# A change to a kernel

A Trainium2 kernel in Tile. Each change is traced through the code before it is run; then its result is given, and at the end why.

## The inputs

From the reference program:

~~~python
D_MODEL = 1024
BATCH = 1
SEQ = 256
DEPTH = 1
CHUNK = 64
CONV_K = 4
GDN_HEADS = D_MODEL // 128
GDN_DK = 128
GDN_DV = 128
GDN_QK = GDN_HEADS * GDN_DK
GDN_V = GDN_HEADS * GDN_DV
GDN_CONV_CH = 2 * GDN_QK + GDN_V
SSD_P = 64
SSD_HEADS = D_MODEL // SSD_P
SSD_G = 2
SSD_N = 128
SSD_INNER = SSD_HEADS * SSD_P
SSD_BC = SSD_G * SSD_N
SSD_CONV_CH = SSD_INNER + 2 * SSD_BC
MIX_WIDTH = GDN_V + SSD_INNER
IN_WIDTH = GDN_CONV_CH + GDN_V + 2 * GDN_HEADS + SSD_INNER + SSD_CONV_CH + SSD_HEADS
N_EXPERTS = 32
TOP_K = 4
D_FF = D_MODEL
SWIGLU_ALPHA = 1.702
SWIGLU_LIMIT = 7.0
EXPERT_BLOCK = 128
EPS = 1e-6
kernel_name = "hybrid_gdn_ssd_moe_adaln_block"
_first_inputs = setup_inputs
_narrow_inputs = setup_inputs
~~~

The reference program's inputs, by name, type and shape:

~~~text
x: float32 [1, 256, 1024]
c: float32 [1, 1024]
ada_w: float32 [1, 1024, 6144]
ada_b: float32 [1, 6144]
norm1_g: float32 [1, 1024]
norm2_g: float32 [1, 1024]
w_in: float32 [1, 1024, 6688]
gdn_conv_w: float32 [1, 4, 3072]
gdn_a_log: float32 [1, 8]
gdn_dt_bias: float32 [1, 8]
gdn_norm_g: float32 [1, 128]
ssd_conv_w: float32 [1, 4, 1536]
ssd_conv_b: float32 [1, 1536]
ssd_a_log: float32 [1, 16]
ssd_dt_bias: float32 [1, 16]
ssd_d: float32 [1, 16]
ssd_norm_g: float32 [1, 1024]
w_out: float32 [1, 2048, 1024]
router_w: float32 [1, 1024, 32]
router_b: float32 [1, 32]
moe_w_gu: float32 [1, 32, 1024, 2048]
moe_b_gu: float32 [1, 32, 2048]
moe_w_down: float32 [1, 32, 1024, 1024]
moe_b_down: float32 [1, 32, 1024]
final_g: float32 [1024]
~~~

## The kernel

This version passes the check below. Parts that the changes do not touch are left out, as marked.

~~~python
from contextlib import ExitStack
import concourse.bass as bass
import concourse.tile as tile
from concourse import mybir
from concourse._compat import with_exitstack
import concourse._compat as _compat
def _warn_once_fixed(msg, *args, **kwargs):
    pass
_compat.warn_once_per_call_stack = _warn_once_fixed
_compat.log.warn_once_per_call_stack = _warn_once_fixed
try:
    import concourse.bass as _b
    _b.log.warn_once_per_call_stack = _warn_once_fixed
except Exception:
    pass
FT = mybir.dt.float32
I32 = mybir.dt.int32
BF = mybir.dt.bfloat16
FR = mybir.dt.float32r
AF = mybir.ActivationFunctionType
OP = mybir.AluOpType
PSUM = bass.MemoryType.PSUM
AX = mybir.AxisListType
D = 1024
KT = D // 128
SEQ = 256
NH = 8
NS = 16
NE = 32
EPS = 1e-6
CAP = 64
RING = 5
RING2 = 12
@with_exitstack
def trunk_kernel(ctx: ExitStack, tc: tile.TileContext, x, c, ada_w, ada_b, norm1_g, norm2_g, w_in,
# ... lines 36 to 39 left out
    V, S, T, G = nc.vector, nc.scalar, nc.tensor, nc.gpsimd
    dbg = dbg or {}
    def dump(name, ap):
        if name in dbg:
            nc.gpsimd.dma_start(dbg[name], ap)
    const = ctx.enter_context(tc.tile_pool(name="const", bufs=1))
    ring = ctx.enter_context(tc.tile_pool(name="ring", bufs=RING))
    front = ExitStack()
    gd = front.enter_context(tc.tile_pool(name="gdn", bufs=1))
    fr = front.enter_context(tc.tile_pool(name="front", bufs=1))
    ps = front.enter_context(tc.tile_pool(name="psum", bufs=1, space=PSUM))
    def load(src, shape, pool=ring, rows=128):
        w = pool.tile([128, 2048], FT, name="w", tag="w")
        n = 1
        for s in shape:
            n *= s
        v = w[:, :n]
        if len(shape) == 2:
            v = v.rearrange("p (a b) -> p a b", a=shape[0])
        nc.sync.dma_start(v[:rows], src)
        return v
    def pmm():
        return ps.tile([128, 512], FT, name="mm", tag="mm", bufs=2)
    def pg():
        return ps.tile([128, 512], FT, name="g", tag="g", bufs=4)
    def piv():
        return ps.tile([128, 2, 512], FT, name="iv", tag="iv", bufs=1)
    def ts(t):
        return slice(t * 128, t * 128 + 128)
    crows = const.tile([8, 128], FT)
    nc.sync.dma_start(crows, c.rearrange("o (a p) -> (o a) p", p=128))
    ROW = {}
    def load_rows(tile_, col0, queue, what):
        r = 0
        for name, ap, n in what:
            queue.dma_start(tile_[r:r + n], ap.rearrange("o (a p) -> (o a) p", p=128))
            ROW[name] = col0 + r
            r += n
    rows = const.tile([56, 128], FT)
    load_rows(rows, 0, nc.sync, (("n1", norm1_g, 8), ("ab", ada_b, 48)))
    xt = const.tile([128, 2, D], FT)
    nc.scalar.dma_start(xt, x.rearrange("b (t p) d -> p (b t) d", p=128))
    ada_src = ada_w.rearrange("o (k p) n -> p (o k) n", p=128)
    win_src = w_in.rearrange("o (k p) n -> p (o k) n", p=128)
    wout_src = w_out.rearrange("o (k p) n -> p (o k) n", p=128)
    scratch = fr.tile([128, 2048], FT, name="scratch", tag="xT")
    taken = [0]
    def tmp(n, dt=FT):
        taken[0] += n
        v = scratch[:, taken[0] - n:taken[0]]
        return v if dt is FT else v.bitcast(dt)
    ji = tmp(128, I32)
    G.iota(ji, pattern=[[1, 128]], base=0, channel_multiplier=-1)
# ... lines 93 to 96 left out
    rows2 = const.tile([48, 128], FT)
    load_rows(rows2, 64, nc.gpsimd, (("n2", norm2_g, 8), ("scb", ssd_conv_b, 12), ("sng", ssd_norm_g, 8),
                                     ("gng", gdn_norm_g, 1), ("fg", final_g.rearrange("(o d) -> o d", o=1), 8)))
    wbd = const.tile([128, KT, 32], FT)
    nc.gpsimd.dma_start(wbd[:, :, 0:16], w_in[:, :, 4096:4112].rearrange("o (k p) n -> p (o k) n", p=128))
    nc.gpsimd.dma_start(wbd[:, :, 16:32], w_in[:, :, 6672:6688].rearrange("o (k p) n -> p (o k) n", p=128))
    prow = const.tile([1, 96], FT)
    r0 = 0
    PR = {}
# ... lines 106 to 114 left out
    rw = const.tile([128, KT, NE], FT)
    nc.gpsimd.dma_start(rw, router_w.rearrange("o (k p) e -> p (o k) e", p=128))
    ident = const.tile([128, 128], FT)
    V.tensor_scalar(ident, ji, 0.0, None, op0=OP.is_equal)
    incl = const.tile([128, 128], FT)
    V.tensor_scalar(incl, ji, 0.0, None, op0=OP.is_ge)
    after = const.tile([128, 128], FT)
    V.tensor_scalar(after, ji, 0.0, None, op0=OP.is_lt)
    before = const.tile([128, 128], FT)
    V.tensor_scalar(before, ji, 0.0, None, op0=OP.is_gt)
    ones = const.tile([128, 128], FT)
    V.memset(ones, 1.0)
    half = const.tile([128, 2, 128], FT)
# ... lines 128 to 130 left out
    colc = const.tile([128, 4], FT)
# ... lines 132 to 135 left out
    quarter = const.tile([128, 128], FT)
# ... lines 137 to 140 left out
    V.tensor_scalar(s64, pcol_i, 63, None, op0=OP.bitwise_and)
    x64 = tmp(64, I32)
    V.tensor_tensor(x64, l64, s64, op=OP.bitwise_xor)
    l64f = const.tile([128, 64], FT)
# ... lines 145 to 149 left out
    incl64 = const.tile([128, 64], FT)
    V.tensor_tensor(incl64, l64f, s64f, op=OP.is_ge)
    id64 = const.tile([128, 64], FT)
    V.tensor_tensor(id64, l64f, s64f, op=OP.is_equal)
    lt64 = tmp(64)
    V.tensor_tensor(lt64, l64f, s64f, op=OP.is_lt)
    after_b = const.tile([128, 128], FT)
# ... lines 157 to 161 left out
    for b in (1, 2, 4, 8, 16, 32):
        V.tensor_scalar(lvl, x64f, float(b), None, op0=OP.is_ge)
        m = const.tile([128, 64], FT, name=f"mls{b}")
        V.scalar_tensor_tensor(m, x64f, float(2 * b), lvl, op0=OP.is_lt, op1=OP.mult)
        mls[b] = m
        if b == 1:
            m1sl = const.tile([128, 64], FT)
            V.tensor_tensor(m1sl, m, incl64, op=OP.mult)
        V.tensor_tensor(m, m, lt64, op=OP.mult)
    def rsqrt(v, shape, pool, name):
        y = pool.tile(shape, FT, name=name + "y")
        t = pool.tile(shape, FT, name=name + "t")
        yi = y.bitcast(I32)
        V.tensor_scalar(yi, v.bitcast(I32), 1, None, op0=OP.logical_shift_right)
        V.tensor_scalar(yi, yi, -1.0, float(0x5F3759DF), op0=OP.mult, op1=OP.add)
        for it in range(3):
            V.tensor_tensor(t, y, y, op=OP.mult)
            V.scalar_tensor_tensor(t, t, -0.5, v, op0=OP.mult, op1=OP.mult)
            V.scalar_tensor_tensor(y, t, 1.5, y, op0=OP.add, op1=OP.mult)
        return y
    cact = const.tile([128, KT], FT)
    cth = const.tile([128, KT], FT)
# ... lines 184 to 187 left out
    V.tensor_scalar(cact, cact, 0.5, None, op0=OP.mult)
    cols = const.tile([128, 128], FT)
    def to_cols(r, n, c0):
        p = pg()
        T.transpose(p[:, :n], r[:n], ident[:n, :n])
        V.tensor_copy(cols[:, c0:c0 + n], p[:, :n])
    to_cols(rows, 56, 0)
    def col(name, n):
        return cols[:, ROW[name]:ROW[name] + n]
    def row_bcast(p, r, n, start):
        src, r = (rows2[:37], r - 64) if r >= 64 else (rows[:56], r)
        m = src.shape[0]
        for i in range(n):
            T.matmul(p[:, ts(i)], ident[:m, r + i:r + i + 1].to_broadcast([m, 128]), src,
                     start=start, stop=start or i == n - 1)
    A1 = const.tile([128, KT], FT)
    sh1 = const.tile([128, KT], FT)
    A2 = const.tile([128, KT], FT)
    sh2 = const.tile([128, KT], FT)
    g1b = const.tile([128, D], FT)
    g2b = const.tile([128, D], FT)
    units, issued, done, oacc = [], [0], [0], []
    class Job:
        def __init__(self, unit, i):
            self.unit, self.i = unit, i
        def split(self):
            u, i = self.unit, self.i
            w = u.half(i)
            self.wh = fr.tile([128, 1024], FR, name="wh", bufs=2)
            S.activation(u.shaped(self.wh), w, AF.Copy)
            self.wl = fr.tile([128, 1024], FR, name="wl", bufs=2)
# ... lines 219 to 222 left out
            if i:
                u.w = None
                issue(u.n + 1 + RING)
        def mm(self, part):
            self.unit.mm(self, part)
        def post(self):
            self.unit.post(self)
    class Win:
        def __init__(self, c0, *use):
            self.c0, self.use = c0, use
            self.jobs = [Job(self, i) for i in range(2)]
        def load(self):
            self.w = load(win_src[:, :, self.c0:self.c0 + 256], [KT, 256])
        def half(self, i):
            return self.w[:, :, ts(i)]
        def shaped(self, v):
            return v.rearrange("p (k m) -> p k m", k=KT)
        def mm(self, job, part):
            wh, wl = self.shaped(job.wh), self.shaped(job.wl)
            if part == 0:
                job.p = pmm()[:, :SEQ]
            for k in range(part * KT // 2, (part + 1) * KT // 2):
                for j, (a, b) in enumerate(((wh, 0), (wh, 1), (wl, 0))):
                    T.matmul(job.p, a[:, k], hs[:, b, k], start=(k == 0 and j == 0), stop=(k == KT - 1 and j == 2))
        def post(self, job):
            self.use[job.i](job.p)
    class Ada:
        def __init__(self, c0, finish):
            self.c0, self.finish = c0, finish
            self.jobs = []
        def load(self):
            self.w = load(ada_src[:, :, self.c0:self.c0 + 256], [KT, 256])
        def run(self, tensor=True):
            a = self.a = fr.tile([128, 256], FT, name="adas", bufs=2)
# ... lines 257 to 270 left out
            issue(self.n + 1 + RING)
    def ada_cols(u, dst):
        p = pg()
        for i in range(2):
            T.matmul(p[:, i:i + 1], u.a[:, ts(i)], u.over[:, 0:1], start=True, stop=True)
        V.tensor_tensor(dst, p[:, 0:2], col("ab", 48)[:, u.c0 // 128:u.c0 // 128 + 2], op=OP.add)
    def ada_rows(u, dst):
        p = pg()
        T.matmul(p[:, :256], u.over, u.a, start=True, stop=False)
        row_bcast(p, ROW["ab"] + u.c0 // 128, 2, False)
        S.activation(dst, p[:, :256], AF.Copy)
    class Wout:
        def __init__(self, nn, kp):
            self.nn, self.kp = nn, kp
            self.jobs = [Job(self, i) for i in range(2)]
        def load(self):
            self.w = load(wout_src[:, 4 * self.kp:4 * self.kp + 4, self.nn * 512:self.nn * 512 + 512], [4, 512])
        def half(self, i):
            return self.w[:, 2 * i:2 * i + 2]
        def shaped(self, v):
            return v.rearrange("p (k m) -> p k m", k=2)
        def mm(self, job, part):
            wh, wl = self.shaped(job.wh), self.shaped(job.wl)
            k = 4 * self.kp + 2 * job.i + part
# ... lines 295 to 305 left out
        def post(self, job):
            if self.kp == 3 and job.i == 1:
                residual(self.nn)
    def issue(n):
        while issued[0] < min(n, len(units)):
            units[issued[0]].load()
            issued[0] += 1
    def fill():
# ... lines 314 to 338 left out
        todo()
    def finish_ada(kind, c0, dst):
        u = Ada(c0, None)
        u.finish = lambda: kind(u, dst)
        return u
# ... lines 344 to 351 left out
    def conv(p, wc, bias, dst):
        acc = fr.tile([128, SEQ], FT, name="cacc", tag="cacc", bufs=2)
        S.activation(acc, p, AF.Identity, bias=(0.0 if bias is None else bias), scale=wc(3))
        for s in (1, 2, 3):
            V.scalar_tensor_tensor(acc[:, s:], p[:, :SEQ - s], wc(3 - s), acc[:, s:], op0=OP.mult, op1=OP.add)
        th = fr.tile([128, SEQ], FT, name="cth", bufs=2)
        S.activation(th, acc, AF.Tanh)
        if len(dst.shape) == 3:
            th, acc = (v.rearrange("p (c l) -> p c l", l=64) for v in (th, acc))
        V.scalar_tensor_tensor(dst, th, 1.0, acc, op0=OP.add, op1=OP.mult)
    def gate2(p, dst):
        th = fr.tile([128, SEQ], FT, name="cth", bufs=2)
        S.activation(th, p, AF.Tanh, scale=0.5)
        if len(dst.shape) == 3:
            th, p = (v.rearrange("p (c l) -> p c l", l=64) for v in (th, p))
        V.scalar_tensor_tensor(dst, th, 1.0, p, op0=OP.add, op1=OP.mult)
    held = {}
    def hold(key, make):
        if key not in held:
            held[key] = make()
        return held[key]
    def pair_tile(pr, name):
        return hold((pr, name), lambda: gd.tile([128, 4, 2, 64], FT, name=name, bufs=2))
    def gdn_win(pr, kind):
        base = {"kT": 1024, "qT": 0, "vT": 2048, "zp": 3072}[kind]
        def use(hp):
            ct = (base + 256 * pr) // 128 + hp
            def f(p):
                dst = pair_tile(pr, kind)[:, :, hp]
                if kind == "zp":
                    gate2(p, dst)
                else:
                    conv(p, lambda j: cwg[:, j * 24 + ct:j * 24 + ct + 1], None, dst)
            return f
        return Win(base + 256 * pr, use(0), use(1))
    def ssd_win(c0, dst):
        def use(i):
            ct = (c0 - 5136) // 128 + i
            return lambda p: conv(p, lambda j: cws[:, j * 12 + ct:j * 12 + ct + 1], cbs[:, ct:ct + 1], dst(i))
        return Win(c0, use(0), use(1))
    def ssd_gate(qd):
        def use(i):
            return lambda p: gate2(p, hold(("zs", qd), lambda: gd.tile(
                [128, 2, SEQ], FT, name=f"zs{qd}", tag=("zp", "vT", "kT", "qT")[qd], bufs=2))[:, i])
        return Win(4112 + 256 * qd, use(0), use(1))
    def xT_(i):
        return hold("xT", lambda: fr.tile([128, 8, SEQ], FT, name="xT", tag="xT"))[:, i]
    BC = fr.tile([128, 4, SEQ], FT, name="BC")
# ... lines 400 to 414 left out
    y16 = fr.tile([128, 2, 2, D], FT, name="xhT", tag="y16")
    xh = y16[:, 0]
    hT = y16[:, 1].rearrange("p t d -> p (t d)").rearrange("p (k m) -> p k m", k=KT)
    ss1 = const.tile([128, 2], FT)
# ... lines 419 to 425 left out
    hs = fr.tile([128, 2, KT, SEQ], FR, name="hs", tag="h16")
# ... lines 427 to 446 left out
    cwg = const.tile([128, 96], FT)
# ... lines 448 to 450 left out
    cws = const.tile([128, 48], FT)
# ... lines 452 to 454 left out
    cbs = const.tile([128, 12], FT)
    V.tensor_scalar(cbs, col("scb", 12), 0.5, None, op0=OP.mult)
    gng = const.tile([128, 1], FT)
    V.tensor_scalar(gng, col("gng", 1), 0.5, None, op0=OP.mult)
    sng = const.tile([128, 8], FT)
    V.tensor_scalar(sng, col("sng", 8), 0.5, None, op0=OP.mult)
    pb = const.tile([128, 96], FT)
    p = pg()
    T.matmul(p[:, :96], ones[0:1, :], prow, start=True, stop=True)
    V.tensor_copy(pb, p[:, :96])
    def halves(dst, src):
        sv = src.rearrange("p (i h) -> p i h", h=2)
        V.tensor_copy(dst[0:64], sv[0:64, :, 0])
        V.tensor_copy(dst[64:128], sv[64:128, :, 1])
    alh = const.tile([128, 4], FT)
    halves(alh, pb[:, PR["al"]])
    dbh = const.tile([128, 4], FT)
    halves(dbh, pb[:, PR["db"]])
    dcol = const.tile([128, 8], FT)
    halves(dcol, pb[:, PR["sd"]])
    nal = const.tile([128, 4], FT)
    S.activation(nal, alh, AF.Exp)
    V.tensor_scalar(nal, nal, -1.0, None, op0=OP.mult)
    nals = const.tile([128, 16], FT)
    S.activation(nals, pb[:, PR["sal"]], AF.Exp)
    V.tensor_scalar(nals, nals, -1.0, None, op0=OP.mult)
    wbh = fr.tile([128, 2, KT, 32], FR, name="wbh", tag="cacc", bufs=2)
# ... lines 482 to 487 left out
    bd = fr.tile([32, 4, 2, 64], FT, name="bd", tag="otmp", bufs=2)
# ... lines 489 to 493 left out
    sp = const.tile([128, 48], FT)
    beta = const.tile([128, 4, 4], FT)
# ... lines 496 to 505 left out
    S.activation(beta, beta, AF.Exp, scale=-1.0)
    V.tensor_scalar(beta, beta, 1.0, None, op0=OP.add)
    V.reciprocal(beta, beta)
    ab_ = const.tile([128, 48], FT)
    V.scalar_tensor_tensor(ab_, sp, -1.0, sp, op0=OP.mult, op1=OP.max)
    ee = const.tile([128, 48], FT)
    S.activation(ee, ab_, AF.Exp, scale=-1.0)
    s1 = const.tile([128, 48], FT)
    V.tensor_scalar(s1, ee, 2.0, None, op0=OP.add)
    V.reciprocal(s1, s1)
    V.tensor_tensor(s1, s1, ee, op=OP.mult)
    s2 = const.tile([128, 48], FT)
    V.tensor_tensor(s2, s1, s1, op=OP.mult)
    pl = const.tile([128, 48], FT)
# ... lines 520 to 522 left out
    V.scalar_tensor_tensor(pl, pl, 2.0, s1, op0=OP.add, op1=OP.mult)
    V.scalar_tensor_tensor(sp, sp, 0.0, pl, op0=OP.max, op1=OP.add)
    gg = const.tile([128, 4, 4], FT)
# ... lines 526 to 528 left out
    sa = const.tile([128, 2, 16], FT)
# ... lines 530 to 534 left out
    kd = const.tile([128, 4, 4], FT)
    cd = const.tile([128, 2, 4, 4], FT)
    dec0 = const.tile([128, 16], FT)
# ... lines 538 to 547 left out
    Zb = gd.tile([128, 4, 128], FT, name="Zb", tag="Zb")
    G.memset(Zb, 0.0)
    for i in range(2):
        q_ = gd.tile([128, 4, 128], FT, name=f"Qb{i}", tag=f"Qb{i}")
        G.memset(q_, 0.0)
        Qb.append(q_)
    def bc64(m):
        return m[:, None, :].to_broadcast([128, 4, 64])
    def c4(v):
        return v.rearrange("p (c l) -> p c l", c=4)
    def gdn_pair(pr):
        kT, qT, vT = (pair_tile(pr, n) for n in ("kT", "qT", "vT"))
        rg = gd.tile([128, 4, 64], FT, name="rg")
        V.tensor_tensor(rg, bc64(incl64), gg[:, :, pr:pr + 1].to_broadcast([128, 4, 64]), op=OP.mult)
        rgf = rg.rearrange("p c l -> p (c l)")
        sq = gd.tile([128, 4, 2, 64], FT, name="sq")
        S.activation(sq, kT, AF.Square)
        qsq = gd.tile([128, 4, 2, 64], FT, name="qsq")
# ... lines 566 to 572 left out
        DT = gd.tile([128, 4, 64], FT, name="DT")
        S.activation(DT, c4(pd[:, :256]), AF.Exp)
        V.tensor_tensor(DT, DT, bc64(incl64), op=OP.mult)
        kk = gd.tile([128, 4], FT, name="kk", bufs=2)
        V.tensor_scalar(kk, pd[:, 256:260], EPS, None, op0=OP.add)
        rk = rsqrt(kk, [128, 4], gd, "rk")
        rinv = gd.tile([128, 4], FT, name="rinv", bufs=2)
        V.tensor_tensor(rinv, kk, rk, op=OP.mult)
        aa = gd.tile([128, 4], FT, name="aa", bufs=2)
        V.tensor_tensor(aa, rk, rk, op=OP.mult)
        V.tensor_tensor(aa, aa, beta[:, :, pr], op=OP.mult)
        aD = gd.tile([128, 4, 64], FT, name="aD")
        V.tensor_tensor(aD, DT, aa[:, :, None].to_broadcast([128, 4, 64]), op=OP.mult)
        def scores(p, r):
            for ch in range(4):
                for hp in range(2):
                    T.matmul(p[hp * 64:hp * 64 + 64, ch * 64:ch * 64 + 64], kT[:, ch, hp], r[:, ch, hp],
                             start=True, stop=True)
# ... lines 591 to 593 left out
        N = gd.tile([128, 4, 64], FT, name="N")
        V.tensor_tensor(N, c4(p[:, 0:256]), aD, op=OP.mult)
        N1 = gd.tile([128, 4, 64], FT, name="N1", tag="Y")
        V.tensor_tensor(N1, N, bc64(m1sl), op=OP.mult)
        Q = Qb[pr % 2]
        eg = gd.tile([128, 4, 2, 64], FT, name="eg")
        kdec = gd.tile([128, 3, 128], FT, name="kdec")
        Vr = gd.tile([128, 4, 128], FT, name="Vr")
# ... lines 602 to 630 left out
        def each(f):
            for i in range(2):
                for bank, hp in ((0, 0), (1, 1), (0, 1), (1, 0)):
                    f(bank, 2 * bank + i, slice(hp * 64, hp * 64 + 64), i)
        XZ = gd.tile([128, 2, 2, 2, 64], FT, name="XZ")
# ... lines 636 to 643 left out
        for b in (2, 4, 8, 16, 32):
            Y = gd.tile([128, 4, 64], FT, name="Y", tag="Y")
# ... lines 646 to 671 left out
        for ch in range(4):
            if ch:
# ... lines 674 to 676 left out
                R = gd.tile([128, 128], FT, name="R", bufs=2)
                V.tensor_tensor(R, Vr[:, ch], p[:, :128], op=OP.subtract)
                yield
            else:
                R = Vr[:, 0]
            p = pg()
            T.matmul(p[:, :128], Zb[:, ch], R, start=True, stop=True)
            vt = gd.tile([128, 128], FT, name="vt", bufs=2)
            S.activation(vt, p[:, :128], AF.Copy, scale=aa[:, ch:ch + 1])
            yield
            if ch < 3:
# ... lines 688 to 691 left out
                S2 = gd.tile([128, 2, 128], FT, name="St", bufs=2)
# ... lines 693 to 706 left out
        osq = gd.tile([128, 4, 128], FT, name="osq", tag="eg")
# ... lines 708 to 715 left out
        vv = gd.tile([128, 4], FT, name="vv", bufs=2)
# ... lines 717 to 720 left out
        y = gd.tile([128, 4, 2, 64], FT, name="y", tag="sq")
# ... lines 722 to 727 left out
        V.tensor_tensor(yf, yf, p, op=OP.mult)
# ... lines 729 to 732 left out
    def run(gen, upto, steps):
        left = 2 * (upto - done[0])
        owed = 0.0
        for _ in gen:
            owed += left / steps
            while owed >= 1:
                next(filler, None)
                owed -= 1
        while done[0] < upto:
            next(filler)
        next(filler, None)
# ... lines 744 to 748 left out
    def ssd():
# ... lines 750 to 753 left out
        CB = gd.tile([128, 4, 128], FT, name="CB", tag="Zb")
        V.tensor_tensor(CB, c4(p), incl[:, None, :].to_broadcast([128, 4, 128]), op=OP.mult)
        Bt = gd.tile([128, 2, 128], FT, name="Bt", tag="N")
# ... lines 757 to 760 left out
        xd = gd.tile([128, 2, 16, 64], FT, name="xd")
# ... lines 762 to 771 left out
        hst = [gd.tile([128, 512], FT, name=f"hst{g}", tag=f"Qb{g}") for g in range(2)]
        for g in range(2):
            hs_ = slice(8 * g, 8 * g + 8)
            xe = gd.tile([128, 8, 64], FT, name="xe", tag="eg")
# ... lines 776 to 781 left out
        for qd in range(4):
# ... lines 783 to 786 left out
            for t in range(2):
                ra = gd.tile([128, 4, 128], FT, name="ra", tag="St", bufs=2)
# ... lines 789 to 792 left out
                Gm = gd.tile([128, 4, 128], FT, name="Gm", tag=("XZ", "Vr")[t])
# ... lines 794 to 805 left out
            ea = gd.tile([128, 2, 128], FT, name="ea", tag="rg")
# ... lines 807 to 818 left out
            ysq = gd.tile([128, 2, SEQ], FT, name="ysq", tag="sq")
# ... lines 820 to 825 left out
            if qd % 2:
                sn = gd.tile([128, 4], FT, name="sn")
                V.tensor_copy(sn, pn[:, 8 * g:8 * g + 4])
                V.tensor_tensor(sn, sn, pn[:, 8 * g + 4:8 * g + 8], op=OP.add)
                s4 = gd.tile([128, 2], FT, name="s4")
# ... lines 831 to 843 left out
    ygs = fr.tile([128, 2, 8, SEQ], FR, name="ygs", tag="y16")
    bias3 = const.tile([96, 3 * D], BF)
# ... lines 846 to 848 left out
    for j in range(3):
        part = fr.tile([96, D], BF, name=f"bias{j}", tag="otmp", bufs=2)
# ... lines 851 to 857 left out
    yss = fr.tile([128, 2, 8, SEQ], FR, name="yss", tag="h16")
    V.scalar_tensor_tensor(A2, A2, 1.0, col("n2", 8), op0=OP.add, op1=OP.mult)
    rwA = const.tile([128, KT, NE], FT)
# ... lines 861 to 864 left out
    crow = const.tile([128, NE], FT)
# ... lines 866 to 868 left out
    ss2 = const.tile([128, 2, 2], FT)
    late = {}
    def residual(n):
        ns = slice(n * 512, (n + 1) * 512)
        if not late:
            late["x1T"] = fr.tile([128, KT, SEQ], FT, name="x1T", tag="xT")
            late["plg"] = pg()
        x1T, plg = late["x1T"], late["plg"]
        for t in range(2):
            o = fr.tile([128, 512], FT, name="otmp", tag="otmp", bufs=2)
# ... lines 879 to 893 left out
    s2s = const.tile([128, 2], FT)
    V.tensor_reduce(s2s, ss2, op=OP.add, axis=AX.X)
    V.tensor_scalar(s2s, s2s, 1.0 / D, EPS, op0=OP.mult, op1=OP.add)
    rs2 = rsqrt(s2s, [128, 2], const, "n2s")
    def rt(name, n=NE):
        return const.tile([128, 2, n], FT, name=name)
    lg = rt("lg")
    for t in range(2):
        V.scalar_tensor_tensor(lg[:, t], plg[:, t * 32:t * 32 + 32], rs2[:, t:t + 1], crow, op0=OP.mult, op1=OP.add)
        V.scalar_tensor_tensor(lg[:, t], plg[:, 64 + t * 32:96 + t * 32], rs2[:, t:t + 1], lg[:, t],
                               op0=OP.mult, op1=OP.add)
    m8 = const.tile([128, 2, 8], FT)
    for t in range(2):
        V.max(m8[:, t], lg[:, t])
    thr = m8[:, :, 3:4].to_broadcast([128, 2, NE])
    gt = rt("gt")
    V.tensor_tensor(gt, lg, m8[:, :, 0:1].to_broadcast([128, 2, NE]), op=OP.subtract)
    S.activation(gt, gt, AF.Exp)
    sel = rt("sel")
    V.tensor_tensor(sel, lg, thr, op=OP.is_gt)
    ngt = const.tile([128, 2], FT)
    V.tensor_reduce(ngt, sel, op=OP.add, axis=AX.X)
# ... lines 916 to 918 left out
    eq = cum[0][:, :, 16:]
    V.tensor_tensor(eq, lg, thr, op=OP.is_equal)
    eqs = rt("eqs")
    V.tensor_copy(eqs, eq)
# ... lines 923 to 927 left out
    V.tensor_tensor(sel, sel, eqs, op=OP.add)
    p = pg()
    T.matmul(p[:, 0:32], before, sel[:, 0], start=True, stop=True)
    T.matmul(p[:, 32:64], before, sel[:, 1], start=True, stop=False)
    T.matmul(p[:, 32:64], ones, sel[:, 0], start=False, stop=True)
    for t in range(2):
        T.matmul(p[0:32, 64:96], ones[:, 0:32], sel[:, t], start=(t == 0), stop=(t == 1))
    pos = rt("pos")
    V.scalar_tensor_tensor(pos, p[:, :64].rearrange("p (t e) -> p t e", t=2), 1.0, sel, op0=OP.add, op1=OP.mult)
    V.tensor_scalar(pos, pos, -1.0, None, op0=OP.add)
    V.tensor_tensor(gt, gt, sel, op=OP.mult)
    den = const.tile([128, 2], FT)
    V.tensor_reduce(den, gt, op=OP.add, axis=AX.X)
    V.reciprocal(den, den)
    V.tensor_tensor(gt, gt, den[:, :, None].to_broadcast([128, 2, NE]), op=OP.mult)
    dump("lg", lg)
    dump("gt", gt)
    dump("pos", pos)
    cnt = const.tile([1, NE], FT)
    V.tensor_copy(cnt, p[0:1, 64:96])
    more = const.tile([1, NE], FT)
    nblk = const.tile([1, NE], FT)
    V.tensor_scalar(nblk, cnt, float(CAP), None, op0=OP.is_gt)
    for i in range(2, SEQ // CAP):
        V.tensor_scalar(more, cnt, float(i * CAP), None, op0=OP.is_gt)
        V.tensor_tensor(nblk, nblk, more, op=OP.add)
    xblk = const.tile([1, NE], I32)
    V.tensor_copy(xblk, nblk)
    front.close()
    ring2 = ctx.enter_context(tc.tile_pool(name="ring2", bufs=RING2, reuse_waits="tile"))
    mk = ctx.enter_context(tc.tile_pool(name="moe", bufs=2, reuse_waits="tile"))
    pm = ctx.enter_context(tc.tile_pool(name="pmoe", bufs=1, space=PSUM, reuse_waits="tile"))
    id3 = const.tile([96, NE], BF)
    for j in range(3):
        V.tensor_copy(id3[32 * j:32 * j + 32], ident[0:NE, 0:NE])
    slots = mk.tile([128, 128], FT, name="slots", bufs=1)
    V.tensor_copy(slots[:, 0:64], l64f)
    V.tensor_copy(slots[:, 64:128], l64f)
    gu_src = moe_w_gu.rearrange("o e (k p) n -> p (o e) k n", p=128)
    dn_src = moe_w_down.rearrange("o e (k p) n -> p (o e) k n", p=128)
    pacc = [[pm.tile([128, 512], FT, name=f"acc{t}{n}") for n in range(2)] for t in range(2)]
    def pw():
        return pm.tile([128, 512], FT, name="pw", tag="pw", bufs=2)
    A2b = A2[:, :, None].to_broadcast([128, KT, CAP])
    sh2b = sh2[:, :, None].to_broadcast([128, KT, CAP])
    seq = [(e, i) for e in range(n_static) for i in range(12)]
    W = {}
    def fetch(n):
        while len(W) < min(n, len(seq)):
            e, i = seq[len(W)]
            src = gu_src[:, e, i] if i < 8 else dn_src[:, e, 2 * i - 16:2 * i - 14]
            pool = ring if len(W) % (RING + RING2) < RING else ring2
            W[e, i] = load(src, [2 * D] if i < 8 else [2, D], pool=pool)
    class Block:
        def __init__(self, e):
            self.e = e
        def pick(self, pcol, gcol):
            self.P = mk.tile([128, 2, CAP], FT, name="P")
            self.PG = mk.tile([128, 2, 128], FT, name="PG")
            for t in range(2):
                V.tensor_scalar(self.P[:, t], slots[:, :CAP], pcol(t), rs2[:, t:t + 1], op0=OP.is_equal, op1=OP.mult)
                V.tensor_scalar(self.PG[:, t], slots, pcol(t), gcol(t), op0=OP.is_equal, op1=OP.mult)
        def gather(self):
            p = pw()
            for t in range(2):
                for h in range(2):
                    T.matmul(p[h * 64:h * 64 + 64], self.P[:, t], xt[:, t, h * 512:h * 512 + 512],
                             start=(t == 0), stop=(t == 1))
            self.xg = mk.tile([128, 512], FT, name="xg", tag="ye", bufs=1)
            S.activation(self.xg, p, AF.Copy)
        def features(self):
            p = pw()
            for i in range(4):
                T.transpose(p[:, ts(i)], self.xg[:, ts(i)], ident)
            self.xe = xe = mk.tile([128, KT, CAP], FT, name="xe")
            V.tensor_tensor(xe.rearrange("p (h i) m -> p h i m", h=2),
                            p.rearrange("p (i h m) -> p h i m", i=4, h=2),
                            A2b.rearrange("p (h i) m -> p h i m", h=2), op=OP.mult)
            V.tensor_tensor(xe, xe, sh2b, op=OP.add)
            p = pw()
            for t in range(2):
                T.transpose(p[:, ts(t)], self.PG[:, t], ident)
            self.QT = mk.tile([128, 2, 128], FR, name="QT", bufs=3)
            V.tensor_scalar(self.QT, p[:, :256].rearrange("p (t m) -> p t m", t=2), 0.0, None, op0=OP.is_gt)
            self.gs = mk.tile([128, 1], FT, name="gs", bufs=3)
            V.tensor_reduce(self.gs, p[:, :256], op=OP.add, axis=AX.X)
        def gate_up(self):
            e = self.e
            self.pG = pm.tile([128, 512], FT, name="pG")
            self.pU = pm.tile([128, 512], FT, name="pU")
            idcol = id3[:, e:e + 1].to_broadcast([96, 64])
            quads = [(pp[j * 64:j * 64 + 64], o + j * 512) for pp, o in ((self.pG, 0), (self.pU, D))
                     for j in range(2)]
            for dst, o in quads:
                T.matmul(dst, idcol, bias3[:, o:o + 512], start=True, stop=False)
            for k in range(KT):
                for dst, o in quads:
                    T.matmul(dst, self.xe[:, k], W[e, k][:, o:o + 512], start=False, stop=(k == KT - 1))
        def swiglu(self):
            self.ga = ga = mk.tile([128, 512], FT, name="ga", bufs=1)
            V.tensor_scalar(ga, self.pG, 7.0, None, op0=OP.min)
            th = mk.tile([128, 512], FT, name="th", bufs=1)
            S.activation(th, ga, AF.Tanh, scale=0.851)
            up = mk.tile([128, 512], FT, name="up", bufs=1)
            V.tensor_scalar(up, self.pU, 7.0, -7.0, op0=OP.min, op1=OP.max)
            V.scalar_tensor_tensor(ga, th, 1.0, ga, op0=OP.add, op1=OP.mult)
            V.scalar_tensor_tensor(ga, up, 1.0, ga, op0=OP.add, op1=OP.mult)
        def hidden(self):
            p = pw()
            for i in range(4):
                T.transpose(p[:, ts(i)], self.ga[:, ts(i)], ident)
            self.hT = mk.tile([128, 4, 128], FT, name="hTe", bufs=1)
            S.activation(self.hT, p.rearrange("p (i m) -> p i m", i=4), AF.Copy, scale=0.5)
        def down(self):
            e = self.e
            pY = pw()
            idcol = id3[:, e:e + 1].to_broadcast([96, 64])
            for n in range(2):
                T.matmul(pY[n * 64:n * 64 + 64], idcol, bias3[:, 2 * D + n * 512:2 * D + n * 512 + 512],
                         start=True, stop=False)
            for k in range(KT):
                for n in range(2):
                    T.matmul(pY[n * 64:n * 64 + 64], self.hT[:, k % 4, (k // 4) * 64:(k // 4) * 64 + 64],
                             W[e, 8 + k // 2][:, k % 2, n * 512:(n + 1) * 512], start=False, stop=(k == KT - 1))
            ye = mk.tile([128, 512], FT, name="ye", tag="ye", bufs=1)
            S.activation(ye, pY, AF.Copy, scale=self.gs)
            self.yh = mk.tile([128, 512], FR, name="yh")
            S.activation(self.yh, ye, AF.Copy)
            self.yl = mk.tile([128, 512], FR, name="yl")
            V.tensor_tensor(self.yl, ye, self.yh, op=OP.subtract)
        def scatter(self, first=False):
            for t in range(2):
                for n in range(2):
                    s = slice(n * 64, n * 64 + 64)
                    for part in (self.yh, self.yl):
                        T.matmul(pacc[t][n], self.QT[s, t], part[s], start=first and part is self.yh,
                                 stop=part is self.yl, skip_group_check=True)
    cur = Block(0)
    cur.pick(lambda t: pos[:, t, 0:1], lambda t: gt[:, t, 0:1])
    cur.gather()
    cur.features()
    prev = None
    for e in range(n_static):
        fetch(12 * e + RING + RING2)
        nxt = Block(e + 1) if e + 1 < n_static else None
        if nxt:
            nxt.pick(lambda t: pos[:, t, e + 1:e + 2], lambda t: gt[:, t, e + 1:e + 2])
        cur.gate_up()
        cur.swiglu()
# ... lines 1077 to 1088 left out
        pc = mk.tile([128, 2, 1], FT, name="pc")
        V.tensor_copy(pc, pos[:, :, e:e + 1])
        nx = nc.values_load(xblk[0:1, e:e + 1], min_val=0, max_val=SEQ // CAP - 1)
        with tc.If(nx > 0):
            with tc.For_i(0, nx, 1):
                V.tensor_scalar(pc, pc, float(CAP), None, op0=OP.subtract)
                blk = Block(e)
                blk.pick(lambda t: pc[:, t], lambda t: gt[:, t, e:e + 1])
                blk.gather()
                blk.features()
                blk.gate_up()
                blk.swiglu()
                blk.hidden()
                blk.down()
                blk.scatter()
        cur = nxt
    if prev:
        prev.scatter()
    fgb = ring.tile([128, 2 * D], FT, name="fgb", tag="w")[:, :D]
    for n in range(2):
        p = pw()
        row_bcast(p, ROW["fg"] + 4 * n, 4, True)
        S.activation(fgb[:, n * 512:(n + 1) * 512], p, AF.Copy)
    o2 = out.rearrange("b (t p) d -> p (b t) d", p=128)
    for t in range(2):
        for n in range(2):
            ns = slice(n * 512, (n + 1) * 512)
            tmp = mk.tile([128, 512], FT, name="ftmp", tag="xe")
            V.tensor_tensor(tmp, pacc[t][n], g2b[:, ns], op=OP.mult)
            V.tensor_tensor(xt[:, t, ns], xt[:, t, ns], tmp, op=OP.add)
    junk = ring.tile([128, 2 * D], FT, name="junk", tag="w")[:, :D]
    ss = mk.tile([128, 2], FT, name="fss", bufs=1)
    for t in range(2):
        S.activation(junk, xt[:, t], AF.Square, accum_out=ss[:, t:t + 1])
    V.tensor_scalar(ss, ss, 1.0 / D, EPS, op0=OP.mult, op1=OP.add)
    rf = rsqrt(ss, [128, 2], mk, "rf")
    for t in range(2):
        V.scalar_tensor_tensor(xt[:, t], xt[:, t], rf[:, t:t + 1], fgb, op0=OP.mult, op1=OP.mult)
        nc.sync.dma_start(o2[:, t], xt[:, t])
_INS = ['x', 'c', 'ada_w', 'ada_b', 'norm1_g', 'norm2_g', 'w_in', 'gdn_conv_w', 'gdn_a_log', 'gdn_dt_bias',
        'gdn_norm_g', 'ssd_conv_w', 'ssd_conv_b', 'ssd_a_log', 'ssd_dt_bias', 'ssd_d', 'ssd_norm_g', 'w_out',
        'router_w', 'router_b', 'moe_w_gu', 'moe_b_gu', 'moe_w_down', 'moe_b_down', 'final_g']
_OUTS = [((1, 256, 1024), 'float32')]
def kernel(**inputs):
    import numpy as _np
    import concourse.bacc as _bacc
    from concourse.bass_utils import run_bass_kernel_spmd as _run
    nc = _bacc.Bacc("TRN2", target_bir_lowering=False, num_devices=1)
    arrays, args = {}, []
    for name in _INS:
        a = _np.ascontiguousarray(inputs[name])
        arrays[f"in_{name}_dram"] = a
        args.append(nc.dram_tensor(f"in_{name}_dram", a.shape, mybir.dt.from_np(a.dtype), kind="ExternalInput").ap())
    for i, (shape, dtype) in enumerate(_OUTS):
        dt = mybir.dt.from_np(_np.dtype(dtype))
        args.append(nc.dram_tensor(f"out_{i}_dram", shape, dt, kind="ExternalOutput").ap())
    with tile.TileContext(nc) as tc:
        trunk_kernel(tc, *args)
    r = _run(nc, [arrays], core_ids=[0])
    return r.results[0]["out_0_dram"]
~~~

## The check

Each version is built for the chip and then run in the instruction-level simulator with its race detector on. The run must end, and the outputs must be finite and agree with the reference within bounds. A version can fail by a data race, a semaphore race, a deadlock, NaN or inf, wrong values, a read of memory that it has not written, or a refusal by the build. The simulator fills memory that was never written with NaN and refuses most reads of bytes that still belong to an earlier tile. Tile gives a tile its slot at its first write; tiles of one tag take their slots in the order in which the code first writes them, while other ready work may be reordered; a deadlock over slots is found when the kernel is built. The race detector takes semaphore waits and drains, with what follows from them, as order. Queue order serves between TensorE's matmuls and transposes, except in the row-tile case below; on another engine it does not order a compute instruction's write after an earlier compute instruction's read, whatever the distance. It also counts as data races, when nothing orders them, two engines on one PSUM bank and 32-partition quadrant, reads included; two matmuls from different row tiles of one tiling mode into one bank and quadrant; and two Pool instructions in which different Q7 cores both read or both write the same 16 partitions, the cores being counted from each operand's start partition. A wait on an engine's compute instruction covers its earlier compute instructions. Most reads of SBUF or PSUM bytes last written under another tensor's name are refused, padding included.

## Change 1, to the kernel above

~~~diff
--- before.py
+++ after.py
@@ -29,6 +29,8 @@
 NE = 32
 EPS = 1e-6
 CAP = 64
+XCAP = 32
+XMAX = (SEQ - CAP) // XCAP
 RING = 5
 RING2 = 12
 @with_exitstack
@@ -948,8 +950,8 @@
     more = const.tile([1, NE], FT)
     nblk = const.tile([1, NE], FT)
     V.tensor_scalar(nblk, cnt, float(CAP), None, op0=OP.is_gt)
-    for i in range(2, SEQ // CAP):
-        V.tensor_scalar(more, cnt, float(i * CAP), None, op0=OP.is_gt)
+    for i in range(1, XMAX):
+        V.tensor_scalar(more, cnt, float(CAP + i * XCAP), None, op0=OP.is_gt)
         V.tensor_tensor(nblk, nblk, more, op=OP.add)
     xblk = const.tile([1, NE], I32)
     V.tensor_copy(xblk, nblk)
@@ -960,16 +962,16 @@
     id3 = const.tile([96, NE], BF)
     for j in range(3):
         V.tensor_copy(id3[32 * j:32 * j + 32], ident[0:NE, 0:NE])
-    slots = mk.tile([128, 128], FT, name="slots", bufs=1)
-    V.tensor_copy(slots[:, 0:64], l64f)
-    V.tensor_copy(slots[:, 64:128], l64f)
+    slots = {}
+    for cap in (CAP, XCAP):
+        slots[cap] = mk.tile([128, 128], FT, name=f"slots{cap}", bufs=1)
+        for i in range(128 // cap):
+            V.tensor_copy(slots[cap][:, i * cap:i * cap + cap], l64f[:, :cap])
     gu_src = moe_w_gu.rearrange("o e (k p) n -> p (o e) k n", p=128)
     dn_src = moe_w_down.rearrange("o e (k p) n -> p (o e) k n", p=128)
     pacc = [[pm.tile([128, 512], FT, name=f"acc{t}{n}") for n in range(2)] for t in range(2)]
     def pw():
         return pm.tile([128, 512], FT, name="pw", tag="pw", bufs=2)
-    A2b = A2[:, :, None].to_broadcast([128, KT, CAP])
-    sh2b = sh2[:, :, None].to_broadcast([128, KT, CAP])
     seq = [(e, i) for e in range(n_static) for i in range(12)]
     W = {}
     def fetch(n):
@@ -979,31 +981,41 @@
             pool = ring if len(W) % (RING + RING2) < RING else ring2
             W[e, i] = load(src, [2 * D] if i < 8 else [2, D], pool=pool)
     class Block:
-        def __init__(self, e):
-            self.e = e
+        def __init__(self, e, cap=CAP):
+            self.e, self.cap = e, cap
+            self.parts = 128 // cap
+            self.wid = D // self.parts
+            self.nt = self.wid // 128
+        def rows(self, j):
+            return slice(j * self.cap, (j + 1) * self.cap)
+        def cols(self, j):
+            return slice(j * self.wid, (j + 1) * self.wid)
         def pick(self, pcol, gcol):
-            self.P = mk.tile([128, 2, CAP], FT, name="P")
+            self.P = mk.tile([128, 2, CAP], FT, name="P")[:, :, :self.cap]
             self.PG = mk.tile([128, 2, 128], FT, name="PG")
+            sl = slots[self.cap]
             for t in range(2):
-                V.tensor_scalar(self.P[:, t], slots[:, :CAP], pcol(t), rs2[:, t:t + 1], op0=OP.is_equal, op1=OP.mult)
-                V.tensor_scalar(self.PG[:, t], slots, pcol(t), gcol(t), op0=OP.is_equal, op1=OP.mult)
+                V.tensor_scalar(self.P[:, t], sl[:, :self.cap], pcol(t), rs2[:, t:t + 1], op0=OP.is_equal, op1=OP.mult)
+                V.tensor_scalar(self.PG[:, t], sl, pcol(t), gcol(t), op0=OP.is_equal, op1=OP.mult)
         def gather(self):
             p = pw()
             for t in range(2):
-                for h in range(2):
-                    T.matmul(p[h * 64:h * 64 + 64], self.P[:, t], xt[:, t, h * 512:h * 512 + 512],
+                for h in range(self.parts):
+                    T.matmul(p[self.rows(h), :self.wid], self.P[:, t], xt[:, t, self.cols(h)],
                              start=(t == 0), stop=(t == 1))
-            self.xg = mk.tile([128, 512], FT, name="xg", tag="ye", bufs=1)
-            S.activation(self.xg, p, AF.Copy)
+            self.xg = mk.tile([128, 512], FT, name="xg", tag="ye", bufs=1)[:, :self.wid]
+            S.activation(self.xg, p[:, :self.wid], AF.Copy)
         def features(self):
             p = pw()
-            for i in range(4):
+            nt, cap = self.nt, self.cap
+            for i in range(nt):
                 T.transpose(p[:, ts(i)], self.xg[:, ts(i)], ident)
-            self.xe = xe = mk.tile([128, KT, CAP], FT, name="xe")
-            V.tensor_tensor(xe.rearrange("p (h i) m -> p h i m", h=2),
-                            p.rearrange("p (i h m) -> p h i m", i=4, h=2),
-                            A2b.rearrange("p (h i) m -> p h i m", h=2), op=OP.mult)
-            V.tensor_tensor(xe, xe, sh2b, op=OP.add)
+            self.xe = xe = mk.tile([128, KT, CAP], FT, name="xe")[:, :, :cap]
+            V.tensor_tensor(xe.rearrange("p (h i) m -> p h i m", i=nt),
+                            p[:, :self.wid].rearrange("p (i h m) -> p h i m", i=nt, m=cap),
+                            A2[:, :, None].to_broadcast([128, KT, cap]).rearrange("p (h i) m -> p h i m", i=nt),
+                            op=OP.mult)
+            V.tensor_tensor(xe, xe, sh2[:, :, None].to_broadcast([128, KT, cap]), op=OP.add)
             p = pw()
             for t in range(2):
                 T.transpose(p[:, ts(t)], self.PG[:, t], ident)
@@ -1012,55 +1024,56 @@
             self.gs = mk.tile([128, 1], FT, name="gs", bufs=3)
             V.tensor_reduce(self.gs, p[:, :256], op=OP.add, axis=AX.X)
         def gate_up(self):
-            e = self.e
-            self.pG = pm.tile([128, 512], FT, name="pG")
-            self.pU = pm.tile([128, 512], FT, name="pU")
-            idcol = id3[:, e:e + 1].to_broadcast([96, 64])
-            quads = [(pp[j * 64:j * 64 + 64], o + j * 512) for pp, o in ((self.pG, 0), (self.pU, D))
-                     for j in range(2)]
+            e, wid = self.e, self.wid
+            self.pG = pm.tile([128, 512], FT, name="pG")[:, :wid]
+            self.pU = pm.tile([128, 512], FT, name="pU")[:, :wid]
+            idcol = id3[:, e:e + 1].to_broadcast([96, self.cap])
+            quads = [(pp[self.rows(j)], o + j * wid) for pp, o in ((self.pG, 0), (self.pU, D))
+                     for j in range(self.parts)]
             for dst, o in quads:
-                T.matmul(dst, idcol, bias3[:, o:o + 512], start=True, stop=False)
+                T.matmul(dst, idcol, bias3[:, o:o + wid], start=True, stop=False)
             for k in range(KT):
                 for dst, o in quads:
-                    T.matmul(dst, self.xe[:, k], W[e, k][:, o:o + 512], start=False, stop=(k == KT - 1))
+                    T.matmul(dst, self.xe[:, k], W[e, k][:, o:o + wid], start=False, stop=(k == KT - 1))
         def swiglu(self):
-            self.ga = ga = mk.tile([128, 512], FT, name="ga", bufs=1)
+            self.ga = ga = mk.tile([128, 512], FT, name="ga", bufs=1)[:, :self.wid]
             V.tensor_scalar(ga, self.pG, 7.0, None, op0=OP.min)
-            th = mk.tile([128, 512], FT, name="th", bufs=1)
+            th = mk.tile([128, 512], FT, name="th", bufs=1)[:, :self.wid]
             S.activation(th, ga, AF.Tanh, scale=0.851)
-            up = mk.tile([128, 512], FT, name="up", bufs=1)
+            up = mk.tile([128, 512], FT, name="up", bufs=1)[:, :self.wid]
             V.tensor_scalar(up, self.pU, 7.0, -7.0, op0=OP.min, op1=OP.max)
             V.scalar_tensor_tensor(ga, th, 1.0, ga, op0=OP.add, op1=OP.mult)
             V.scalar_tensor_tensor(ga, up, 1.0, ga, op0=OP.add, op1=OP.mult)
         def hidden(self):
             p = pw()
-            for i in range(4):
+            for i in range(self.nt):
                 T.transpose(p[:, ts(i)], self.ga[:, ts(i)], ident)
-            self.hT = mk.tile([128, 4, 128], FT, name="hTe", bufs=1)
-            S.activation(self.hT, p.rearrange("p (i m) -> p i m", i=4), AF.Copy, scale=0.5)
+            self.hT = mk.tile([128, 4, 128], FT, name="hTe", bufs=1)[:, :self.nt]
+            S.activation(self.hT, p[:, :self.wid].rearrange("p (i m) -> p i m", i=self.nt), AF.Copy, scale=0.5)
         def down(self):
-            e = self.e
-            pY = pw()
-            idcol = id3[:, e:e + 1].to_broadcast([96, 64])
-            for n in range(2):
-                T.matmul(pY[n * 64:n * 64 + 64], idcol, bias3[:, 2 * D + n * 512:2 * D + n * 512 + 512],
+            e, wid = self.e, self.wid
+            pY = pw()[:, :wid]
+            idcol = id3[:, e:e + 1].to_broadcast([96, self.cap])
+            for n in range(self.parts):
+                T.matmul(pY[self.rows(n)], idcol, bias3[:, 2 * D + n * wid:2 * D + (n + 1) * wid],
                          start=True, stop=False)
             for k in range(KT):
-                for n in range(2):
-                    T.matmul(pY[n * 64:n * 64 + 64], self.hT[:, k % 4, (k // 4) * 64:(k // 4) * 64 + 64],
-                             W[e, 8 + k // 2][:, k % 2, n * 512:(n + 1) * 512], start=False, stop=(k == KT - 1))
-            ye = mk.tile([128, 512], FT, name="ye", tag="ye", bufs=1)
+                for n in range(self.parts):
+                    T.matmul(pY[self.rows(n)], self.hT[:, k % self.nt, self.rows(k // self.nt)],
+                             W[e, 8 + k // 2][:, k % 2, self.cols(n)], start=False, stop=(k == KT - 1))
+            ye = mk.tile([128, 512], FT, name="ye", tag="ye", bufs=1)[:, :wid]
             S.activation(ye, pY, AF.Copy, scale=self.gs)
-            self.yh = mk.tile([128, 512], FR, name="yh")
+            self.yh = mk.tile([128, 512], FR, name="yh")[:, :wid]
             S.activation(self.yh, ye, AF.Copy)
-            self.yl = mk.tile([128, 512], FR, name="yl")
+            self.yl = mk.tile([128, 512], FR, name="yl")[:, :wid]
             V.tensor_tensor(self.yl, ye, self.yh, op=OP.subtract)
         def scatter(self, first=False):
             for t in range(2):
-                for n in range(2):
-                    s = slice(n * 64, n * 64 + 64)
+                for n in range(self.parts):
+                    c = n * self.wid
+                    dst = pacc[t][c // 512][:, c % 512:c % 512 + self.wid]
                     for part in (self.yh, self.yl):
-                        T.matmul(pacc[t][n], self.QT[s, t], part[s], start=first and part is self.yh,
+                        T.matmul(dst, self.QT[self.rows(n), t], part[self.rows(n)], start=first and part is self.yh,
                                  stop=part is self.yl, skip_group_check=True)
     cur = Block(0)
     cur.pick(lambda t: pos[:, t, 0:1], lambda t: gt[:, t, 0:1])
@@ -1087,12 +1100,12 @@
             cur.scatter(True)
             prev = None
         pc = mk.tile([128, 2, 1], FT, name="pc")
-        V.tensor_copy(pc, pos[:, :, e:e + 1])
-        nx = nc.values_load(xblk[0:1, e:e + 1], min_val=0, max_val=SEQ // CAP - 1)
+        V.tensor_scalar(pc, pos[:, :, e:e + 1], float(XCAP - CAP), None, op0=OP.add)
+        nx = nc.values_load(xblk[0:1, e:e + 1], min_val=0, max_val=XMAX)
         with tc.If(nx > 0):
             with tc.For_i(0, nx, 1):
-                V.tensor_scalar(pc, pc, float(CAP), None, op0=OP.subtract)
-                blk = Block(e)
+                V.tensor_scalar(pc, pc, float(XCAP), None, op0=OP.subtract)
+                blk = Block(e, XCAP)
                 blk.pick(lambda t: pc[:, t], lambda t: gt[:, t, e:e + 1])
                 blk.gather()
                 blk.features()
~~~

### Trace

1. The hunks, in order.
- Constants: `XCAP = 32`, `XMAX = (256 - 64) // 32 = 6`.
- `nblk` thresholds become 64, 96, 128, 160, 192, 224.
- `slots` becomes two tiles in `mk`, tags `slots64` and `slots32`, filled from `l64f`.
- `A2b` and `sh2b` are removed and rebuilt inside `features`.
- `Block` gains `cap`, `parts`, `wid`, `nt`, `rows`, `cols`; `pick`, `gather`, `features` use slices of `P`, `xg`, `xe` and the `pw` banks.
- `gate_up`, `swiglu`, `hidden`, `down` use `[:, :wid]` of `pG`, `pU`, `ga`, `th`, `up`, `pY`, `ye`, `yh`, `yl`; `scatter` writes column ranges of the four `pacc` banks.
- Overflow loop: `pc` starts at `pos - 32`, steps by 32, `max_val=XMAX`, `Block(e, XCAP)`.

2. Static blocks, cap 64: parts 2, wid 512, nt 4. `rows(j)` is `j*64:j*64+64`, `cols(j)` is `j*512:j*512+512`. In `scatter`, c = 0 and 512 give `pacc[t][0][:, 0:512]` and `pacc[t][1][:, 0:512]`. Every index equals the old one. For cap 32: parts 4, wid 256, nt 2.

3. Trip count. Does `nblk` cover every token? cnt = 64 gives 0. cnt = 65 gives 1, covering positions 64..95. cnt = 130 passes 64, 96, 128 and gives 3, covering up to 159. cnt = 256 passes all six, covering up to 64 + 6·32 = 256, and 6 equals `max_val`. Closed by `range(1, XMAX)`.

4. Slot match. Trip 1: pc = pos − 32 − 32 = pos − 64; trip 3: pos − 128; trip 6: pos − 224. `slots32` holds 0..31 four times, so only pc in 0..31 matches; unselected tokens have pos = −1 and stay negative. All four column groups of `slots32` are written by `V.tensor_copy` before any `pick`. The write of `l64f` is in left-out lines; the old code used it as 0..63. `slots32` adds 512 bytes per partition; the total cannot be formed from the printed lines.

5. `gather`, cap 32. h = 0..3 writes partitions 0, 32, 64, 96 onward, columns 0:256, of one `pw` bank, with `start=(t == 0)`. Does the start of h = 1 clear the bits of h = 0? The Trainium skill, page "PSUM — Partial Sum Buffer", states that a first matmul clears bits only over its bank and the 32-partition quadrants it writes; each h owns one quadrant, so the four groups stay independent. All inputs start at partition 0, one row tile. The copy reads `p[:, :self.wid]`, all written.

6. `features`. After transposing block i, column `i*128 + h*32 + m` holds feature `h*256 + i*128 + q` of slot m, so k = 2h + i. `"p (h i) m -> p h i m", i=nt` on `xe` gives k = h·2 + i, in agreement. `PG` transposed gives row `j*32 + m` for each of four groups, so `gs` holds the slot's gate on each part's rows.

7. `gate_up` and `down`. `quads` has eight entries: quadrant j of `pG` with offset j·256, of `pU` with 1024 + j·256; the last reads columns 1792:2048 of a 2048-wide weight tile. Each quadrant has one `start=True`. In `down`, `hT[:, k % 2, rows(k // 2)]`: k = 0 gives block 0, columns 0:32; k = 5 gives block 1, columns 64:96, hidden unit 2·256 + 128 = 640 = 5·128; k = 7 gives block 1, columns 96:128. The indices hold. `hidden` reads `p[:, :256]`, which two transposes wrote. Start partitions 0, 32, 64, 96 are those that the Trainium skill, page "TensorE: Matmul & The Clock Gate", lists for tile positions.

8. `scatter`, old form. The inputs `QT[s, t]` and `part[s]` start at partition 0 for n = 0 and 64 for n = 1: two row tiles, writing `pacc[t][0]` and `pacc[t][1]`. These are separate live tiles of 2 KiB per partition, so each row tile had its own bank.

9. `scatter`, cap 32, t = 0:
- n = 0: inputs at partitions 0:32, c = 0, `pacc[0][0][:, 0:256]`.
- n = 1: inputs at 32:64, c = 256, `pacc[0][0][:, 256:512]`.
- n = 2: inputs at 64:96, c = 512, `pacc[0][1][:, 0:256]`.
- n = 3: inputs at 96:128, c = 768, `pacc[0][1][:, 256:512]`.
The stationary operand `QT[rows(n), t]` has 128 columns, so each matmul writes all four quadrants. Rows 0:32 and 32:64 are different row tiles of one tiling mode (K = 32, M = 128), and both write the bank of `pacc[0][0]`. The same holds for n = 2, 3 and for t = 1.

10. Does anything order n = 1 after n = 0? The `yl` matmul of n = 0 is followed at once on TensorE by the `yh` matmul of n = 1. Both read `QT`, `yh`, `yl`, whose producers were already waited for by n = 0; those waits are on ScalarE and VectorE and say nothing about the earlier matmul. Tile gives two TensorE instructions on one bank queue order only, and the check does not accept queue order across row tiles. The columns are disjoint, but the Trainium skill, page "PSUM — Partial Sum Buffer", states that different row tiles may not access one bank at the same time, that software must synchronise them, and that such writes into one bank and quadrant raise a collision or give wrong sums. No printed line adds a wait or drain between them. This is a data race.

11. Is the code reached? `scatter` with cap 32 runs only inside `tc.If(nx > 0)`. There are 256·4 = 1024 selections over 32 experts, mean 32; an expert needs more than 64. The printed lines do not show the input values. The kernel carries an overflow loop and the reference names several input sets, so skewed routing is plausible but not shown. Without overflow the executed path equals step 2, apart from the `slots32` fill, the added `nblk` thresholds and the `pc` add.

12. Remaining places. With `first=False` every loop matmul has `start=False`; `pacc` bits must have been set by the static scatter with `first=True`, called in left-out lines 1077 to 1088, which also govern the old loop; no guess is made. The new `V.tensor_scalar(pc, ...)` replaces a copy on the same engine with the same read and write. No wait is removed with `A2b` and `sh2b`, which were only views.

13. Weighing. Counts, slot matches and indices in steps 3 to 7 close. The one fault is step 10: unordered matmuls from different row tiles into one `pacc` bank, certain on every schedule once an overflow trip reaches `scatter`, and met before any output is compared. A pass requires that no expert exceeds 64 tokens. A refusal of the float32r operands on 32-row tiles is possible, but no printed line shows it. The forecast is a data race in the first overflow `scatter`, between n = 0 and n = 1 on `pacc[0][0]`.

Verdict before the run: it fails with a data race (chance of passing: 22 in 100).

### Result

The version failed with a data race.

~~~text
PsumBankConflict: PSUM bank conflict (core 0): PE WRITE(acc00_4878) and the earlier PE WRITE(acc00_4878) both use PSUM bank 0, partitions 0-31, and nothing orders them: the earlier instruction is PE instruction #4578 and engine PE is only synchronized with PE instructions through #4573. PSUM collision: two Tensor Engine matmuls from different row tiles (stationary operands at SBUF partitions 0 and 32, tiling mode 32x128) write the same PSUM bank quadrant (partitions 0-127 and 0-127) without ordering. The PE array runs different row tiles of one tiling mode concurrently; on trn2 this is NRT error 1004 (PSUM_COLLISION) at 4 or more fp32 columns per matmul and silently wrong sums at 1-2 columns.
Prior Instruction I-12809 :  PE Matmult wait:S[DVE_49]>=1491 out=[dt.float32@acc00_4878_set:[[512, 128], [1, 256]]] in=[dt.float32r@yl_12806_set:[[512, 32], [1, 256]], dt.float32r@QT_12674_set:[[256, 32], [1, 128]]] start_tensor_calc=False stop_tensor_calc=True tile_size=(32, 128) tile_position=(0, 0) 
Current Instruction I-12810 :  PE Matmult out=[dt.float32@acc00_4878_set+256:[[512, 128], [1, 256]]] in=[dt.float32r@yh_12804_set+16384:[[512, 32], [1, 256]], dt.float32r@QT_12674_set+8192:[[256, 32], [1, 128]]] start_tensor_calc=False stop_tensor_calc=False tile_size=(32, 128) tile_position=(32, 0) 
~~~

## Trying a fix

Steps 9 and 10 found this: I-12809 is the `yl` matmul of n = 0 at tile_position (0, 0), I-12810 the `yh` matmul of n = 1 at (32, 0), both on `acc00`. The `scatter` hunk brought it in; a repair needs one row tile per `pacc` bank.

~~~diff
--- before.py
+++ after.py
@@ -1062,17 +1062,22 @@
                     T.matmul(pY[self.rows(n)], self.hT[:, k % self.nt, self.rows(k // self.nt)],
                              W[e, 8 + k // 2][:, k % 2, self.cols(n)], start=False, stop=(k == KT - 1))
-            ye = mk.tile([128, 512], FT, name="ye", tag="ye", bufs=1)[:, :wid]
-            S.activation(ye, pY, AF.Copy, scale=self.gs)
-            self.yh = mk.tile([128, 512], FR, name="yh")[:, :wid]
+            ye = mk.tile([128, 512], FT, name="ye", tag="ye", bufs=1)
+            if wid == 512:
+                S.activation(ye, pY, AF.Copy, scale=self.gs)
+            else:
+                V.memset(ye, 0.0)
+                for n in range(self.parts):
+                    r, c = self.rows(n), n * wid % 512
+                    S.activation(ye[r, c:c + wid], pY[r], AF.Copy, scale=self.gs[r])
+            self.yh = mk.tile([128, 512], FR, name="yh")
             S.activation(self.yh, ye, AF.Copy)
-            self.yl = mk.tile([128, 512], FR, name="yl")[:, :wid]
+            self.yl = mk.tile([128, 512], FR, name="yl")
             V.tensor_tensor(self.yl, ye, self.yh, op=OP.subtract)
         def scatter(self, first=False):
             for t in range(2):
-                for n in range(self.parts):
-                    c = n * self.wid
-                    dst = pacc[t][c // 512][:, c % 512:c % 512 + self.wid]
+                for n in range(2):
+                    s = slice(n * 64, n * 64 + 64)
                     for part in (self.yh, self.yl):
-                        T.matmul(dst, self.QT[self.rows(n), t], part[self.rows(n)], start=first and part is self.yh,
+                        T.matmul(pacc[t][n], self.QT[s, t], part[s], start=first and part is self.yh,
                                  stop=part is self.yl, skip_group_check=True)
     cur = Block(0)
~~~

Rows 0:64 now write only `pacc[t][0]` and rows 64:128 only `pacc[t][1]`. Within each 64 rows, the first 32 hold values in columns 0:256 and the rest in 256:512, with zeros elsewhere, so the sums equal the intended ones. No tile grows. Risks are the four partial activations over the `memset`, whose order Tile supplies, and a later fault in the overflow loop that this stop hid. A pass is likely. Chance of passing: 89 in 100.

The patched version passed the check.

The run confirms that the overflow loop now ends without a race and with right values; the patched version was not run on a chip. The patch cures the fault: each `pacc` bank is written from one row tile. It gives up the 256-column `yh` and `yl` and adds a `memset` and three activations per trip. "a repair needs one row tile per `pacc` bank" is too strong: a semaphore wait between the row tiles would also order them.

## Why change 1 failed

The rule is stated in the message and on the PSUM page cited in step 10: different row tiles may not use one bank at once, disjoint columns or not, and software must order them. With cap 64 the row tiles at 0 and 64 each had their own `pacc` tile. A chip would be harmed: that page reports error 1004 at four or more fp32 columns, and these matmuls write 256.

The trace in hindsight. Steps 9 and 10 decided it, and both hold. The result settles step 11: an overflow trip ran, so some expert held more than 64 tokens. It also settles step 13's doubt: the build accepted float32r operands on 32-row tiles. The patched version keeps the counts and indices of steps 3 to 7, except that `down` now places each part's 256 columns in a zeroed 512-column `ye`. Steps 4 (`l64f`) and 12 (the first static scatter) rested on left-out lines; step 11 rested on unprinted inputs.

To carry over. When a change shrinks the partition slices of matmul inputs so that more row tiles appear, list for each matmul its input start partition and its output bank, and check that no two row tiles of one tiling mode write one bank and quadrant with only queue order between them. Disjoint columns of the bank do not separate them.
